# A change to a kernel

A Trainium2 kernel in Tile for eight cores. Each change is traced through the code before it is run; then its result is given, and at the end why.

## The inputs

From the reference program:

~~~python
D_MODEL = 2048
BATCH = 1
SEQ = 512
DEPTH = 1
N_MIXERS = 3
HEAD_DIM = 64
N_HEADS = D_MODEL // HEAD_DIM
N_KV = N_HEADS // 8
GQA_GROUP = N_HEADS // N_KV
Q_DIM = N_HEADS * HEAD_DIM
KV_DIM = N_KV * HEAD_DIM
ATTN_SCALE = HEAD_DIM ** -0.5
BLOCK = 128
SWA_WINDOW = 128
DIL_PATTERNS = ((128, 1), (512, 4), (2048, 16))
N_DIL = len(DIL_PATTERNS)
IDX_HEADS = 16
IDX_DIM = 64
TOPK_MAX = 256
D_FF = 256 * math.ceil(8 * D_MODEL / (3 * 256))
DEEPNORM_ALPHA = (2 * DEPTH) ** 0.25
DEEPNORM_BETA = (8 * DEPTH) ** -0.25
LN_EPS = 1e-5
A_IN = Q_DIM + 2 * KV_DIM
B_IN = N_DIL * (Q_DIM + 2 * KV_DIM)
C_SPLITS = (Q_DIM, Q_DIM + KV_DIM, Q_DIM + 2 * KV_DIM,
            Q_DIM + 2 * KV_DIM + IDX_HEADS * IDX_DIM,
            Q_DIM + 2 * KV_DIM + IDX_HEADS * IDX_DIM + IDX_DIM)
C_IN = C_SPLITS[-1] + IDX_HEADS
kernel_name = 'hybrid_swa_dilated_dsa_deepnorm'
_drawn_inputs = setup_float32
def setup_float32(seed: int = 0) -> dict:
    key = jax.random.key(0)
    ks = jax.random.split(key, 12)
    n_a, n_b, n_c = (_n_layers_of(m) for m in range(N_MIXERS))
    def nrm(k, shape, scale):
        return jax.random.normal(k, shape, jnp.float32) * scale
    out_scale = Q_DIM ** -0.5 * DEEPNORM_BETA
    return {
        'x': nrm(ks[0], (BATCH, SEQ, D_MODEL), 1.0),
        'a_w_in': nrm(ks[1], (n_a, D_MODEL, A_IN), D_MODEL ** -0.5),
        'a_sinks': nrm(ks[2], (n_a, N_HEADS), 0.5),
        'a_w_out': nrm(ks[3], (n_a, Q_DIM, D_MODEL), out_scale),
        'b_w_in': nrm(ks[4], (n_b, D_MODEL, B_IN), D_MODEL ** -0.5),
        'b_w_out': nrm(ks[5], (n_b, Q_DIM, D_MODEL), out_scale),
        'c_w_in': nrm(ks[6], (n_c, D_MODEL, C_IN), D_MODEL ** -0.5),
        'c_w_out': nrm(ks[7], (n_c, Q_DIM, D_MODEL), out_scale),
        'ln_g': 1.0 + nrm(ks[8], (DEPTH, 2, D_MODEL), 0.02),
        'ln_b': nrm(ks[9], (DEPTH, 2, D_MODEL), 0.02),
        'ffn_w_gate_up': nrm(ks[10], (DEPTH, D_MODEL, 2 * D_FF), D_MODEL ** -0.5),
        'ffn_w_down': nrm(ks[11], (DEPTH, D_FF, D_MODEL), D_FF ** -0.5 * DEEPNORM_BETA),
    }
def setup_float32(seed=0):
    import zlib
    import numpy as np
    out = dict(_drawn_inputs(seed))
    spreads = {}
    factors = {'a_sinks': 3.987}
    for name, (base, spread) in spreads.items():
        noise = np.random.default_rng([zlib.crc32(name.encode()), seed]).standard_normal(out[name].shape)
        drawn = base * np.exp(spread * noise) if base else spread * noise
        out[name] = __import__('jax').numpy.asarray(drawn.astype(out[name].dtype))
    for name, factor in factors.items():
        out[name] = (out[name] * factor).astype(out[name].dtype)
    return out
def setup_inputs():
    return {k: jnp.asarray(v).astype(jnp.bfloat16) for k, v in setup_float32(0).items()}
~~~

## The kernel

This version passes the check below.

~~~python
import numpy as np
import concourse.bass as bass
from concourse import mybir
BF = mybir.dt.bfloat16
F32 = mybir.dt.float32
A = mybir.AluOpType
F = mybir.ActivationFunctionType
AX = mybir.AxisListType
ALPHA = float(2.0 ** 0.25)
EPS = 1e-5
D = 2048
KC = 16
NQ = 4
ALL = [list(range(8))]
def input_shard_spec():
    eight = ("core_a", "core_b", "hbm")
    return {
        "a_sinks": (None, eight),
        "a_w_out": (None, None, eight),
        "ffn_w_down": (None, None, eight),
    }
def kernel(tc, ins, outs):
    with tc.manual_schedule():
        _body(tc, ins, outs)
def _body(tc, ins, outs):
    nc = tc.nc
    x, w_in, sinks = ins["x"], ins["a_w_in"], ins["a_sinks"]
    w_out, w_gu, w_dn = ins["a_w_out"], ins["ffn_w_gate_up"], ins["ffn_w_down"]
    ln_g, ln_b = ins["ln_g"], ins["ln_b"]
    out = outs[0]
    slopes_np = (2.0 ** (-8.0 * np.arange(1, 33) / 32)).astype(np.float32).reshape(8, 4)
    slopes_d = nc.inline_tensor(slopes_np, name="alibi_slopes")
    def bs(q):
        return slice(q * 128, (q + 1) * 128)
    def kp(ap):
        return ap.rearrange("(k p) c -> p k c", p=128)
    def after(inst, dep):
        tc.add_manual_dep(inst.ins, dep.ins.name, mybir.DependencyInfo(mybir.DependencyClass.Sync, mybir.DependencyReason.DATA), reason="load order")
    with (
        tc.sbuf_pool(name="w", bufs=1) as wp,
        tc.sbuf_pool(name="c", bufs=1) as cp,
        tc.sbuf_pool(name="t", bufs=2) as tp,
        tc.sbuf_pool(name="cc", bufs=1) as ccp,
        tc.psum_pool(name="ps", bufs=1) as pp,
    ):
        def ps(shape, dt, tag):
            return pp.tile(shape, dt, name="ps_" + tag, tag=tag, bufs={"tr": 2, "sc": 2, "mm": 3, "st": 1}[tag])
        oTa = ccp.tile([128, NQ * 2048], BF, name="oTa")
        oT = [oTa[:, 2048 * q:2048 * q + 2048].rearrange("p (r c f) -> p r c f", r=8, c=2) for q in range(NQ)]
        zT = ccp.tile([128, NQ, KC, 130], BF, name="zT")
        st = ccp.tile([128, 2, 8, 4], F32, name="st")
        hTa = ccp.tile([128, 40, 512], BF, name="hTa")
        hT = [hTa[:, 8 * j:8 * j + 8, :] for j in range(5)]
        x0T = hTa[:, 0:4, :].rearrange("p a (s c) -> p (a s) c", s=4)
        xaT = [None] + [hTa[:, 4 * q:4 * q + 4, :].rearrange("p a (g k t) -> p (a g) k t", g=2, t=16) for q in range(1, NQ)]
        hTt = ccp.tile([128, 8, 256], BF, name="hTt")
        st2 = ccp.tile([128, NQ, 8, 6], F32, name="st2")
        wkv = hTa[:, 36:40, :].rearrange("p a (s c) -> p (a s) c", s=4).rearrange("p (s k) c -> p s k c", k=2)
        yall = [oTa[:, 2048 * t:2048 * t + 2048].rearrange("p (r f) -> p r f", r=8) for t in range(NQ)]
        shared = [oTa[:], zT[:], st[:], hTa[:], hTt[:], st2[:]]
        with tc.collective(replica_groups=ALL, shared_outs=shared, sems=31) as cc:
            sems = list(cc.sems)
            def send(dst, src, pat, kind="repeat"):
                s = sems.pop(0)
                inc = cc.remote_dma_broadcast_einops(dst, src, remote_sem=s, **{kind: pat})
                cc.wait_inc(s, inc, acquire=[dst])
            def ld(o, i, eng=None):
                return (eng or nc.sync).dma_start(out=o, in_=i)
            front_cm = tc.sbuf_pool(name="front", bufs=1)
            fp = front_cm.__enter__()
            wq = fp.tile([128, KC, 256], BF, name="wq")
            wo = fp.tile([128, KC, 256], BF, name="wo")
            wg = wp.tile([128, KC, 640], BF, name="wg")
            wu = wp.tile([128, KC, 640], BF, name="wu")
            wt = wp.tile([128, KC, 256], BF, name="wt")
            wuf = wu[:].rearrange("p k c -> p (k c)")
            kvr = wuf[:, 0:1024].rearrange("p (k c) -> p k c", k=2)
            kvd = wuf[:, 1024:3072].rearrange("p (s k c) -> p s k c", s=8, k=2)
            wtf = wt[:].rearrange("p k c -> p (k c)")
            x0 = wtf[:, 0:2048]
            xo = wtf[0:48, 2048:4096]
            ld(x0, x[0, 0:128, :])
            sp = nc.sync.partition_id()
            ld(kvr, w_in[0, bass.ds(sp * 256, 256), 2048:2560].rearrange("(k p) c -> p k c", p=128))
            ld(xo, x[0, 128:512, :].rearrange("(t r) f -> t r f", r=8)[:, bass.ds(sp, 1), :].rearrange("t r f -> t (r f)"))
            for i in range(4):
                ld(wq[:, 4 * i:4 * i + 4, :], kp(w_in[0, 512 * i:512 * i + 512, bass.ds(sp * 256, 256)]))
            ap_ = nc.scalar.partition_id()
            slope = cp.tile([128, 4], F32, name="slope")
            ld(slope[:], slopes_d[bass.ds(ap_, 1), :].rearrange("a h -> (a h)").partition_broadcast(128), nc.scalar)
            sk_b = cp.tile([128, 4], BF, name="sk_b")
            ld(sk_b[:], sinks[0, :].partition_broadcast(128), nc.scalar)
            warm = cp.tile([128, 512], BF, name="warm")
            nc.vector.memset(warm[:], 0.0)
            ident_b = cp.tile([128, 128], BF, name="ident_b")
            nc.vector.memset(ident_b[:], 0.0)
            nc.gpsimd.affine_select(out=ident_b[:], in_=ident_b[:], compare_op=A.not_equal, fill=1.0, base=0, pattern=[[-1, 128]], channel_multiplier=1)
            ones_b = cp.tile([128, 128], BF, name="ones_b")
            nc.vector.memset(ones_b[:], 1.0)
            mhalf = cp.tile([128, 2], F32, name="mhalf")
            nc.vector.memset(mhalf[:], -0.5)
            dm = cp.tile([128, 256], F32, name="dm")
            nc.gpsimd.iota(dm[:], pattern=[[-1, 256]], base=128, channel_multiplier=1, allow_small_or_imprecise_dtypes=True)
            nc.gpsimd.affine_select(out=dm[:], in_=dm[:], compare_op=A.is_ge, fill=1e30, base=128, pattern=[[-1, 256]], channel_multiplier=1)
            nc.gpsimd.affine_select(out=dm[:], in_=dm[:], compare_op=A.is_ge, fill=1e30, base=-1, pattern=[[1, 256]], channel_multiplier=-1)
            bias = cp.tile([128, 4, 256], F32, name="bias")
            sink = cp.tile([128, 4], F32, name="sink")
            qT = cp.tile([128, 2, 512], BF, name="qT")
            kvT = cp.tile([128, 512], BF, name="kvT")
            kT2 = cp.tile([128, 512], BF, name="kT2")
            v = cp.tile([128, NQ, 64], BF, name="v")
            def xr(q, k):
                return x0T[:, k, :] if q == 0 else xaT[q][:, :, k, :]
            def xo_view(ap, q):
                return ap if q == 0 else ap.rearrange("p (t r) -> p r t", t=16)
            qps, kps, vps, att, pts, ptp, ops, ons, ots, sps = ({} for _ in range(10))
            marks = {}
            HO = [0, 2, 1, 3]
            def qproj0():
                p = [ps([128, 128], F32, "mm") for c in range(2)]
                for k in range(KC):
                    for c in range(2):
                        nc.tensor.matmul(p[c][:], lhsT=wq[:, k, c * 128:(c + 1) * 128], rhs=xr(0, k), start=(k == 0), stop=(k == KC - 1))
                for c in range(2):
                    nc.scalar.activation(out=qT[:, c, bs(0)], in_=p[c][:], func=F.Copy, scale=-0.125)
            def qproj(q, c):
                if c == 0:
                    qps[q] = ps([128, 2, 128], F32, "mm")
                for k in range(KC):
                    nc.tensor.matmul(xo_view(qps[q][:, c, :], q), lhsT=wq[:, k, c * 128:(c + 1) * 128], rhs=xr(q, k), start=(k == 0), stop=(k == KC - 1))
            def q_evac(q):
                nc.scalar.activation(out=qT[:, :, bs(q)], in_=qps[q][:], func=F.Copy, scale=-0.125)
            def kvproj(q):
                p = kps[q] = ps([128, 128], F32, "mm")
                for k in range(KC):
                    nc.tensor.matmul(xo_view(p[:], q), lhsT=wkv[:, k // 2, k % 2, :], rhs=xr(q, k), start=(k == 0), stop=(k == KC - 1))
            def kv_evac(q):
                nc.vector.tensor_copy(kvT[:, bs(q)], kps[q][:])
            def k_dup(q):
                nc.scalar.copy(kT2[64:128, bs(q)], kvT[0:64, bs(q)])
            def vtrans(q):
                vps[q] = ps([128, 64], BF, "st")
                nc.tensor.transpose(vps[q][:], kvT[64:128, bs(q)], ident_b[64:128, 64:128])
            def v_evac(q):
                nc.vector.tensor_copy(v[:, q, :], vps[q][:])
            class Att:
                pass
            def smm(n):
                a = att[n] = Att()
                a.k0 = 0 if n else 1
                a.W = (2 - a.k0) * 128
                ks = slice((n - 1 + a.k0) * 128, (n + 1) * 128)
                a.s = tp.tile([128, 4, 256], F32, name="s_sb")
                a.nm = tp.tile([128, 4], F32, name="nm")
                a.den = tp.tile([128, 4], F32, name="den")
                a.es = tp.tile([128, 4], F32, name="es")
                a.r = tp.tile([128, 4], F32, name="r")
                a.pb = tp.tile([128, 4, 256], BF, name="pb")
                a.ps = [ps([128, 2, 256], F32, "sc") for j in range(2)]
                for h in HO:
                    j = h % 2
                    nc.tensor.matmul(a.ps[j][:, h // 2, 0:a.W], lhsT=qT[64 * j:64 * j + 64, h // 2, bs(n)], rhs=(kT2 if j else kvT)[64 * j:64 * j + 64, ks], start=True, stop=True)
            def smin(n, i):
                a, h = att[n], HO[i]
                nc.vector.tensor_tensor_reduce(out=a.s[:, h, 0:a.W], in0=a.ps[h % 2][:, h // 2, 0:a.W], in1=bias[:, h, a.k0 * 128:256], scale=1.0,
                                               scalar=sink[:, h:h + 1], op0=A.add, op1=A.min, accum_out=a.nm[:, h:h + 1])
            def sexp(n, i):
                a, h = att[n], HO[i]
                nc.scalar.activation(out=a.pb[:, h, 0:a.W], in_=a.s[:, h, 0:a.W], func=F.Exp, scale=-1.0, bias=a.nm[:, h:h + 1], accum_out=a.den[:, h:h + 1])
            def es_sub(n):
                a = att[n]
                nc.vector.tensor_tensor(out=a.es[:], in0=a.nm[:], in1=sink[:], op=A.subtract)
            def es_exp(n):
                a = att[n]
                nc.scalar.activation(out=a.es[:], in_=a.es[:], func=F.Exp)
            def rcp(n):
                a = att[n]
                nc.vector.tensor_tensor(out=a.r[:], in0=a.den[:], in1=a.es[:], op=A.add)
                nc.vector.reciprocal(out=a.r[:], in_=a.r[:])
            def ptrans(n, kb):
                a = att[n]
                p = ptp[n, kb] = ps([128, 4, 128], BF, "tr")
                for h in HO:
                    nc.tensor.transpose(p[:, h, :], a.pb[:, h, (kb - a.k0) * 128:(kb - a.k0 + 1) * 128], ident_b[:])
            def pt_evac(n, kb):
                pts[n, kb] = tp.tile([128, 4, 128], BF, name=f"pt{kb}")
                (nc.scalar.copy if kb else nc.vector.tensor_copy)(pts[n, kb][:], ptp[n, kb][:])
            def pv(n):
                k0 = att[n].k0
                p = ops[n] = ps([128, 4, 64], F32, "st")
                for h in range(4):
                    for kb in range(k0, 2):
                        nc.tensor.matmul(p[:, h, :], lhsT=pts[n, kb][:, h, :], rhs=v[:, n - 1 + kb, :], start=(kb == k0), stop=(kb == 1))
            def o_norm(n):
                ons[n] = tp.tile([128, 4, 64], BF, name="on")
                nc.vector.tensor_tensor(out=ons[n][:], in0=ops[n][:], in1=att[n].r[:].unsqueeze(2).to_broadcast([128, 4, 64]), op=A.mult)
            def otrans(n):
                ots[n] = ps([128, 2, 128], BF, "st")
                for c in range(2):
                    nc.tensor.transpose(ots[n][:, c, :], ons[n][:, 2 * c:2 * c + 2, :].rearrange("p h d -> p (h d)"), ident_b[:])
            oos = {}
            def o_evac(n):
                oos[n] = tp.tile([128, 2, 128], BF, name="oo")
                marks["oo", n] = nc.scalar.copy(oos[n][:], ots[n][:])
            def o_send(n):
                send(oT[n], oos[n][:], "R p c f -> S p R c f")
            vpid = nc.vector.partition_id()
            bc = cp.tile([128, NQ, 2, 128], F32, name="bc")
            ax1 = cp.tile([128, NQ, 2, 128], BF, name="ax1")
            zk = [cp.tile([128, 2, 128], BF, name=f"zk{q}") for q in range(NQ)]
            gbc = cp.tile([128, 36], F32, name="gbc")
            gba = cp.tile([128, 4], F32, name="gba")
            ops_ = {}
            def outproj(q, c):
                if c == 0:
                    ops_[q] = ps([128, 2, 128], F32, "mm")
                p = ops_[q]
                if True:
                    for k in range(KC):
                        nc.tensor.matmul(p[:, c, :], lhsT=wo[:, k, c * 128:(c + 1) * 128], rhs=oT[q][:, k // 2, k % 2, :], start=(k == 0), stop=(k == KC - 1))
            z2s = {}
            zgs = {}
            sos = {}
            def zpost(q):
                p = ops_[q]
                z = zk[q]
                if q == 0:
                    nc.vector.scalar_tensor_tensor(out=z[:], in0=x0T[:, bass.ds(vpid * 2, 2), :], scalar=ALPHA, in1=p[:], op0=A.mult, op1=A.add)
                else:
                    for c in range(2):
                        nc.vector.scalar_tensor_tensor(out=z[:, c, :].rearrange("p (t r) -> p r t", t=16), in0=xaT[q][:, :, bass.ds(vpid * 2 + c, 1), :].rearrange("p r k t -> p r (k t)"),
                                                       scalar=ALPHA, in1=p[:, c, :].rearrange("p (t r) -> p r t", t=16), op0=A.mult, op1=A.add)
                zg = tp.tile([128, 2, 128], BF, name="zg")
                for c in range(2):
                    marks["z", q] = nc.vector.tensor_scalar(out=zg[:, c, :], in0=z[:, c, :], scalar1=gbc[:, 32 + c:33 + c], scalar2=None, op0=A.mult)
                zgs[q] = zg
            def z_send(q):
                send(zT[:, q, :, 0:128].rearrange("p (r c) f -> p r c f", c=2), zgs[q][:], "R p c f -> S p R c f")
            def z_square(q):
                z = zk[q]
                z2s[q] = tp.tile([128, 2, 128], BF, name="z2")
                if q < 2:
                    nc.gpsimd.tensor_tensor(out=z2s[q][:], in0=z[:], in1=z[:], op=A.mult)
                else:
                    nc.scalar.activation(out=z2s[q][:], in_=z[:], func=F.Square)
            def stats(q):
                z, z2 = zk[q], z2s[q]
                sp_ = sps[q] = ps([128, 2], F32, "sc" if q < 2 else "mm")
                for c in range(2):
                    nc.tensor.matmul(sp_[:, 0:1], lhsT=z[:, c, :], rhs=ones_b[:, 0:1], start=(c == 0), stop=(c == 1))
                for c in range(2):
                    nc.tensor.matmul(sp_[:, 1:2], lhsT=z2[:, c, :], rhs=ones_b[:, 0:1], start=(c == 0), stop=(c == 1))
            def s_evac(q):
                if q % 2 == 0:
                    sos[q // 2] = tp.tile([128, 4], F32, name="so")
                marks["s", q] = nc.vector.tensor_copy(sos[q // 2][:, 2 * (q % 2):2 * (q % 2) + 2], sps[q][:])
            def s_send(q):
                send(st[:, q // 2], sos[q // 2][:], "R p f -> S p R f")
            dgs = {}
            def ln1(q):
                mv = tp.tile([128, 2, 2], F32, name="mv")
                nc.vector.tensor_reduce(out=mv[:], in_=st[:, q // 2].rearrange("p r (q f) -> p q f r", f=2), axis=AX.X, op=A.add)
                nc.vector.tensor_scalar(out=mv[:], in0=mv[:], scalar1=1.0 / D, scalar2=None, op0=A.mult)
                t = tp.tile([128, 2], F32, name="t1")
                nc.vector.tensor_tensor(out=t[:], in0=mv[:, :, 0], in1=mv[:, :, 0], op=A.mult)
                rs = tp.tile([128, 2], F32, name="rs1")
                nc.vector.scalar_tensor_tensor(out=rs[:], in0=mv[:, :, 1], scalar=EPS, in1=t[:], op0=A.add, op1=A.subtract)
                nc.gpsimd.tensor_tensor(out=mv[:, :, 1], in0=rs[:], in1=mhalf[:], op=A.pow)
                hi = tp.tile([128, 2, 2], BF, name="hi")
                nc.vector.tensor_copy(hi[:], mv[:])
                lo = tp.tile([128, 2, 2], F32, name="lo")
                nc.vector.tensor_tensor(out=lo[:], in0=mv[:], in1=hi[:], op=A.subtract)
                hif = tp.tile([128, 2, 2], F32, name="hif")
                nc.vector.tensor_copy(hif[:], hi[:])
                for qq in range(2):
                    dg = tp.tile([128, 2, 2, 128], BF, name="dg")
                    for a, src in enumerate((hif, lo)):
                        for i in range(2):
                            nc.vector.tensor_scalar(out=dg[:, a, i, :], in0=ident_b[:], scalar1=src[:, qq, i:i + 1], scalar2=None, op0=A.mult)
                    dgs[q + qq] = dg
            def ln1_bc(q0):
                for q in (q0, q0 + 1):
                    dg = dgs[q]
                    p = ps([128, 2, 128], F32, "tr")
                    for a in range(2):
                        nc.tensor.matmul(p[:], lhsT=ones_b[:], rhs=dg[:, a], start=(a == 0), stop=(a == 1))
                    nc.scalar.copy(bc[:, q], p[:])
            def resid(q):
                for c in range(2):
                    t2 = tp.tile([128, 128], F32, name="t2")
                    nc.gpsimd.tensor_tensor(out=t2[:], in0=zk[q][:, c, :], in1=bc[:, q, 0, :], op=A.subtract)
                    nc.gpsimd.tensor_tensor(out=t2[:], in0=t2[:], in1=bc[:, q, 1, :], op=A.mult)
                    nc.gpsimd.tensor_scalar(out=ax1[:, q, c, :], in0=t2[:], scalar1=gba[:, c:c + 1], scalar2=gba[:, 2 + c:3 + c], op0=A.mult, op1=A.add)
            csb = cp.tile([128, 12, 2], F32, name="csb")
            csrc = {}
            ups = {}
            def up(w, j, i, hf, tag, qs=(0, 1)):
                if 0 in qs:
                    ups[j, i, hf] = ps([128, 258], F32, tag)
                p = ups[j, i, hf]
                n0 = 130 if hf == 0 else 128
                for qq in qs:
                    q = hf * 2 + qq
                    N = 130 if q == 0 else 128
                    o0 = n0 if qq else 0
                    for k in range(KC):
                        nc.tensor.matmul(p[:, o0:o0 + N], lhsT=w[:, k, j * 128:(j + 1) * 128], rhs=zT[:, q, k, 0:N], start=(k == 0), stop=(k == KC - 1))
                if hf == 0:
                    csrc[2 * j + i] = p
                    return bass.AP(tensor=p[:].tensor, offset=p[:].offset, ap=[p[:].ap[0], [130, 2], [1, 128]])
                return p[:, 0:256].rearrange("p (q t) -> p q t", t=128)
            def evac(j, pg, pu, mu, rstd, hout):
                vals = []
                for i, ps_ in ((0, pg), (1, pu)):
                    p = csrc.pop(2 * j + i, None)
                    if p is not None:
                        nc.vector.tensor_scalar(out=csb[:, 2 * j + i, 0:1], in0=p[:, 128:129], scalar1=-1.0, scalar2=None, op0=A.mult)
                        nc.vector.tensor_copy(csb[:, 2 * j + i, 1:2], p[:, 129:130])
                    a = tp.tile([128, 256], F32, name=f"ev{i}")
                    av = a[:].rearrange("p (q t) -> p q t", t=128)
                    nc.vector.scalar_tensor_tensor(out=av, in0=mu, scalar=csb[:, 2 * j + i, 0:1], in1=ps_, op0=A.mult, op1=A.add)
                    nc.vector.tensor_tensor(out=av, in0=av, in1=rstd, op=A.mult)
                    vals.append(a)
                sg = tp.tile([128, 256], F32, name="sg")
                nc.scalar.activation(out=sg[:], in_=vals[0][:], func=F.Silu, bias=csb[:, 2 * j, 1:2])
                return nc.vector.scalar_tensor_tensor(out=hout, in0=vals[1][:], scalar=csb[:, 2 * j + 1, 1:2], in1=sg[:], op0=A.add, op1=A.mult)
            hjs = {}
            def evac_own(j, hf, pg, pu):
                if hf == 0:
                    hjs[j] = tp.tile([128, 512], BF, name="hj", bufs=3)
                marks["h", j] = evac(j, pg, pu, bc[:, 2 * hf:2 * hf + 2, 0, :], bc[:, 2 * hf:2 * hf + 2, 1, :], hjs[j][:, hf * 256:(hf + 1) * 256])
                if hf == 1:
                    send(hT[j], hjs[j][:], "R p f -> S p R f")
            def warmup(n):
                p = ps([128, 512], F32, "mm")
                for i in range(n):
                    nc.tensor.matmul(p[:], lhsT=warm[:, 0:128], rhs=warm[:], start=True, stop=True)
            warmup(6)
            for hf in range(2):
                p = ps([128, 8, 128], BF, "tr")
                for k in range(8):
                    kk = hf * 8 + k
                    nc.tensor.transpose(p[:, k, :], x0[:, kk * 128:(kk + 1) * 128], ident_b[:])
                if hf == 0:
                    nc.vector.tensor_copy(x0T[:, 0:8, :], p[:])
                else:
                    nc.scalar.copy(x0T[:, 8:16, :], p[:])
            for kk in range(2):
                for part in range(2):
                    o = kvd[:, :, kk, part * 64:part * 64 + 64].rearrange("p (g b) c -> p g b c", b=2)
                    i = kvr[:, kk, part * 256:part * 256 + 256].rearrange("p (g c) -> p g c", g=4).unsqueeze(2).to_broadcast([128, 4, 2, 64])
                    marks["kv"] = nc.vector.tensor_copy(o, i)
            send(wkv, kvd, "R p S k c -> S p R k c", kind="rearrange")
            xow = cp.tile([128, 3, 16, 16], BF, name="xow")
            p = ps([128, 16, 64], BF, "st")
            for k in range(16):
                nc.tensor.transpose(p[:, k, 0:48], xo[:, k * 128:(k + 1) * 128], ident_b[0:48, 0:48])
            for q in range(1, NQ):
                (nc.scalar.copy if q == 3 else nc.vector.tensor_copy)(xow[:, q - 1], p[:, :, 16 * q - 16:16 * q])
            xsend = lambda q: send(xaT[q].rearrange("p r k t -> p r (k t)"), xow[:, q - 1].rearrange("p k t -> p (k t)"), "R p f -> S p R f")
            xsend(1)
            xsend(2)
            xsend(3)
            nc.vector.tensor_scalar(out=sink[:], in0=sk_b[:], scalar1=-1.0, scalar2=None, op0=A.mult)
            for h in range(4):
                nc.vector.tensor_scalar(out=bias[:, h, :], in0=dm[:], scalar1=slope[:, h:h + 1], scalar2=None, op0=A.mult)
            gbr = cp.tile([36, 128], BF, name="gbr")
            ld(gbr[0:16, :], ln_g[0, 0, :].rearrange("(k p) -> k p", p=128))
            ld(gbr[16:32, :], ln_b[0, 0, :].rearrange("(k p) -> k p", p=128))
            ld(gbr[32:34, :], ln_g[0, 0, bass.ds(sp * 256, 256)].rearrange("(k p) -> k p", p=128))
            ld(gbr[34:36, :], ln_b[0, 0, bass.ds(sp * 256, 256)].rearrange("(k p) -> k p", p=128))
            for i in range(2):
                l = ld(wo[:, 8 * i:8 * i + 8, :], kp(w_out[0, 1024 * i:1024 * i + 1024, :]))
                after(l, marks["kv"])
            ld(wg[:, :, 0:256], kp(w_gu[0, :, bass.ds(sp * 640, 256)]))
            def load_wu(i, dep):
                after(ld(wu[:, 8 * i:8 * i + 8, 0:256], kp(w_gu[0, 1024 * i:1024 * i + 1024, bass.ds(sp * 640 + 5632, 256)])), dep)
            warmup(5)
            gbp = []
            def gb_trans():
                gbp.append(ps([128, 36], BF, "st"))
                nc.tensor.transpose(gbp[0][:], gbr[:], ident_b[0:36, 0:36])
            def gb_evac():
                nc.vector.tensor_copy(gbc[:], gbp[0][:])
                nc.vector.tensor_scalar(out=gba[:], in0=gbc[:, 32:36], scalar1=ALPHA, scalar2=None, op0=A.mult)
                nc.vector.tensor_copy(zT[:, 0, :, 128:130], gbc[:, 0:32].rearrange("p (t k) -> p k t", t=2))
            qproj0()
            kvproj(0)
            kv_evac(0)
            qproj(1, 0)
            k_dup(0)
            smm(0)
            vtrans(0)
            qproj(1, 1)
            smin(0, 0)
            smin(0, 1)
            sexp(0, 0)
            v_evac(0)
            smin(0, 2)
            sexp(0, 1)
            smin(0, 3)
            kvproj(1)
            sexp(0, 2)
            es_sub(0)
            sexp(0, 3)
            es_exp(0)
            q_evac(1)
            ptrans(0, 1)
            kv_evac(1)
            kvproj(2)
            rcp(0)
            pt_evac(0, 1)
            k_dup(1)
            vtrans(1)
            smm(1)
            v_evac(1)
            kv_evac(2)
            qproj(3, 0)
            smin(1, 0)
            k_dup(2)
            smin(1, 1)
            sexp(1, 0)
            smin(1, 2)
            kvproj(3)
            sexp(1, 1)
            smin(1, 3)
            sexp(1, 2)
            es_sub(1)
            sexp(1, 3)
            pv(0)
            kv_evac(3)
            qproj(3, 1)
            o_norm(0)
            k_dup(3)
            es_exp(1)
            rcp(1)
            ptrans(1, 0)
            q_evac(3)
            ptrans(1, 1)
            pt_evac(1, 0)
            vtrans(3)
            smm(3)
            pt_evac(1, 1)
            v_evac(3)
            otrans(0)
            qproj(2, 0)
            smin(3, 0)
            o_evac(0)
            load_wu(0, marks["oo", 0])
            smin(3, 1)
            o_send(0)
            sexp(3, 0)
            smin(3, 2)
            sexp(3, 1)
            pv(1)
            smin(3, 3)
            qproj(2, 1)
            sexp(3, 2)
            o_norm(1)
            sexp(3, 3)
            es_sub(3)
            es_exp(3)
            otrans(1)
            q_evac(2)
            ptrans(3, 0)
            rcp(3)
            o_evac(1)
            load_wu(1, marks["oo", 1])
            ptrans(3, 1)
            pt_evac(3, 0)
            smm(2)
            o_send(1)
            pt_evac(3, 1)
            gb_trans()
            outproj(0, 0)
            smin(2, 0)
            gb_evac()
            sexp(2, 0)
            smin(2, 1)
            vtrans(2)
            outproj(0, 1)
            v_evac(2)
            sexp(2, 1)
            smin(2, 2)
            smin(2, 3)
            sexp(2, 2)
            pv(3)
            zpost(0)
            sexp(2, 3)
            outproj(1, 0)
            o_norm(3)
            z_send(0)
            z_square(0)
            es_sub(2)
            ptrans(2, 0)
            es_exp(2)
            rcp(2)
            ptrans(2, 1)
            otrans(3)
            pt_evac(2, 0)
            stats(0)
            pt_evac(2, 1)
            outproj(1, 1)
            s_evac(0)
            o_evac(3)
            o_send(3)
            pv(2)
            zpost(1)
            up(wu, 0, 1, 0, "sc", [0])
            o_norm(2)
            z_send(1)
            z_square(1)
            otrans(2)
            up(wg, 0, 0, 0, "mm", [0])
            o_evac(2)
            o_send(2)
            stats(1)
            outproj(3, 0)
            s_evac(1)
            s_send(1)
            ln1(0)
            u0 = up(wu, 0, 1, 0, "sc", [1])
            outproj(2, 0)
            outproj(3, 1)
            outproj(2, 1)
            zpost(3)
            z_square(3)
            z_send(3)
            g0 = up(wg, 0, 0, 0, "mm", [1])
            zpost(2)
            z_square(2)
            z_send(2)
            ln1_bc(0)
            evac_own(0, 0, g0, u0)
            g1 = up(wg, 1, 0, 0, "st")
            for q in (2, 3):
                stats(q)
                s_evac(q)
            s_send(3)
            u1 = up(wu, 1, 1, 0, "sc")
            ln1(2)
            evac_own(1, 0, g1, u1)
            for w, o in ((wg, 0), (wu, 5632)):
                for kh in range(2):
                    l = ld(w[:, 8 * kh:8 * kh + 8, 256:640], kp(w_gu[0, 1024 * kh:1024 * kh + 1024, bass.ds(sp * 640 + (o + 256), 384)]))
                    after(l, marks["s", 3])
            for i in range(2):
                ld(wt[:, :, 128 * i:128 * i + 128], kp(w_gu[0, :, bass.ds((sp // 2) * 128 + (5120 + 5632 * i), 128)]))
            g2 = cp.tile([128, 256], BF, name="g2")
            ld(g2[:], ln_g[0, 1, bass.ds(sp * 256, 256)].partition_broadcast(128))
            b2 = cp.tile([128, 256], BF, name="b2")
            ld(b2[:], ln_b[0, 1, bass.ds(sp * 256, 256)].partition_broadcast(128))
            for j in range(2):
                g = up(wg, j, 0, 1, "mm")
                u = up(wu, j, 1, 1, "sc")
                if j == 0:
                    ln1_bc(2)
                evac_own(j, 1, g, u)
                if j == 0:
                    thalf = ap_ % 2
                    zh0 = oTa[:, 0:KC * 130].rearrange("p (k f) -> p k f", k=KC)
                    zh = [zh0[:, :, 0:128], oTa[:, KC * 130:KC * 258].rearrange("p (k f) -> p k f", k=KC)]
                    nc.scalar.copy(zh0[:, :, 128:130], zT[:, 0, :, 128:130])
                    for qq in range(2):
                        nc.scalar.copy(zh[qq], zT[:, bass.ds(thalf * 2 + qq, 1), :, 0:128].rearrange("p q k f -> p (q k) f"))
            front_cm.__exit__(None, None, None)
            with tc.sbuf_pool(name="back", bufs=1, reuse_waits="tile") as bp:
                wd = bp.tile([128, 44, 256], BF, name="wd")
                for i in range(4):
                    l = ld(wd[:, i * 11:(i + 1) * 11, :], kp(w_dn[0, i * 1408:(i + 1) * 1408, :]))
                    after(l, marks["h", 1])
                resid(0)
                resid(1)
                def own(j):
                    for hf in range(2):
                        tag = "mm" if hf == 0 else "sc"
                        g = up(wg, j, 0, hf, tag)
                        u = up(wu, j, 1, hf, tag)
                        evac_own(j, hf, g, u)
                own(2)
                resid(2)
                resid(3)
                ht = tp.tile([128, 256], BF, name="ht")
                vhalf = vpid % 2
                pss = []
                for i in range(2):
                    p = ps([128, 258], F32, "mm")
                    for k in range(KC):
                        nc.tensor.matmul(p[:, 0:130], lhsT=wt[:, k, i * 128:(i + 1) * 128], rhs=zh0[:, k, :], start=(k == 0), stop=(k == KC - 1))
                    for k in range(KC):
                        nc.tensor.matmul(p[:, 130:258], lhsT=wt[:, k, i * 128:(i + 1) * 128], rhs=zh[1][:, k, :], start=(k == 0), stop=(k == KC - 1))
                    nc.vector.tensor_scalar(out=csb[:, 10 + i, 0:1], in0=p[:, 128:129], scalar1=-1.0, scalar2=None, op0=A.mult)
                    nc.vector.tensor_copy(csb[:, 10 + i, 1:2], p[:, 129:130])
                    pss.append(bass.AP(tensor=p[:].tensor, offset=p[:].offset, ap=[p[:].ap[0], [130, 2], [1, 128]]))
                evac(5, pss[0], pss[1], bc[:, bass.ds(vhalf * 2, 2), 0, :], bc[:, bass.ds(vhalf * 2, 2), 1, :], ht[:])
                send(hTt[:], ht[:], "R p f -> S p R f")
                own(3)
                own(4)
                epst = cp.tile([128, 1], F32, name="epst")
                nc.vector.memset(epst[:], EPS)
                nc.scalar.activation(out=epst[0:1, :], in_=epst[0:1, :], func=F.Sqrt)
                nc.vector.memset(epst[:], EPS)
                dps = {}
                def down(t, js, first, last):
                    if first:
                        dps[t] = ps([128, 256], F32, "tr" if t < 2 else "mm")
                    p = dps[t]
                    mms = []
                    for j in js:
                        if j == 5:
                            mms += [(hTt[:, 2 * i + t // 2, (t % 2) * 128:(t % 2) * 128 + 128], wd[:, 40 + i, :], p[:]) for i in range(4)]
                            mms += [(ax1[:, t, c, :], ident_b[:], p[:, c * 128:(c + 1) * 128]) for c in range(2)]
                        else:
                            mms += [(hT[j][:, r, bs(t)], wd[:, 5 * r + j, :], p[:]) for r in range(8)]
                    for i, (l_, r_, o_) in enumerate(mms):
                        nc.tensor.matmul(o_, lhsT=l_, rhs=r_, start=(first and i == 0), stop=(last and i == len(mms) - 1), skip_group_check=True)
                fin = {}
                def fin1(t):
                    s6 = tp.tile([128, 6], F32, name="s6")
                    nc.vector.bn_stats(out=s6[:], in_=dps[t][:])
                    send(st2[:, t], s6[:], "R p f -> S p R f")
                def fin2(t):
                    p = dps[t]
                    mv = tp.tile([128, 2], F32, name="mv2")
                    nc.vector.bn_aggr(out=mv[:], in_=st2[:, t].rearrange("p r f -> p (r f)"))
                    sd = tp.tile([128, 1], F32, name="sd")
                    nc.scalar.activation(out=sd[:], in_=mv[:, 1:2], func=F.Sqrt, bias=epst[:])
                    y1 = tp.tile([128, 256], F32, name="y1")
                    nc.vector.scalar_tensor_tensor(out=y1[:], in0=p[:], scalar=mv[:, 0:1], in1=g2[:], op0=A.subtract, op1=A.mult)
                    nc.vector.reciprocal(out=sd[:], in_=sd[:])
                    y2 = tp.tile([128, 256], BF, name="y2")
                    nc.vector.scalar_tensor_tensor(out=y2[:], in0=y1[:], scalar=sd[:], in1=b2[:], op0=A.mult, op1=A.add)
                    n = 32 if t == 3 else 128
                    for a in range(128 // n):
                        rows = slice(n * a, n * a + n)
                        send(yall[t][rows], y2[rows, :], "R p f -> S p R f")
                        nc.sync.dma_start(out=out[0, t * 128 + rows.start:t * 128 + rows.stop, :], in_=yall[t][rows].rearrange("p r f -> p (r f)"))
                early = [0, 1, 2, 5, 3]
                down(0, early, True, False)
                down(1, early, True, False)
                down(0, [4], False, True)
                fin1(0)
                down(1, [4], False, True)
                fin1(1)
                fin2(0)
                down(2, early + [4], True, True)
                fin2(1)
                fin1(2)
                fin2(2)
                down(3, early + [4], True, True)
                fin1(3)
                fin2(3)
~~~

## The check

Each version is built for the chip and then run in the instruction-level simulator with its race detector on. The run must end, and the outputs must be finite and agree with the reference within bounds. A version can fail by a data race, a semaphore race, a deadlock, NaN or inf, wrong values, a read of memory that it has not written, or a refusal by the build. The simulator fills memory that was never written with NaN and refuses most reads of bytes that still belong to an earlier tile. Tile gives a tile its slot at its first write; tiles of one tag take their slots in the order in which the code first writes them, while other ready work may be reordered; a deadlock over slots is found when the kernel is built.

## Change 1, to the kernel above

~~~diff
--- before.py
+++ after.py
@@ -56,6 +56,7 @@
         hTt = ccp.tile([128, 8, 256], BF, name="hTt")
         st2 = ccp.tile([128, NQ, 8, 6], F32, name="st2")
         wkv = hTa[:, 36:40, :].rearrange("p a (s c) -> p (a s) c", s=4).rearrange("p (s k) c -> p s k c", k=2)
+        kvx = [hTa[:, 32 + q, :].rearrange("p (r f) -> p r f", r=8) for q in range(NQ)]
         yall = [oTa[:, 2048 * t:2048 * t + 2048].rearrange("p (r f) -> p r f", r=8) for t in range(NQ)]
         shared = [oTa[:], zT[:], st[:], hTa[:], hTt[:], st2[:]]
         with tc.collective(replica_groups=ALL, shared_outs=shared, sems=31) as cc:
@@ -64,8 +65,13 @@
                 s = sems.pop(0)
                 inc = cc.remote_dma_broadcast_einops(dst, src, remote_sem=s, **{kind: pat})
                 cc.wait_inc(s, inc, acquire=[dst])
+            hsem, hinc, hacq = sems.pop(0), [0], []
+            def hsend(dst, src):
+                hinc[0] += cc.remote_dma_broadcast_einops(dst, src, remote_sem=hsem, repeat="R p f -> S p R f")
+                hacq.append(dst)
             def ld(o, i, eng=None):
                 return (eng or nc.sync).dma_start(out=o, in_=i)
+            tpid = nc.tensor.partition_id()
             front_cm = tc.sbuf_pool(name="front", bufs=1)
             fp = front_cm.__enter__()
             wq = fp.tile([128, KC, 256], BF, name="wq")
@@ -86,6 +92,7 @@
             for i in range(4):
                 ld(wq[:, 4 * i:4 * i + 4, :], kp(w_in[0, 512 * i:512 * i + 512, bass.ds(sp * 256, 256)]))
             ap_ = nc.scalar.partition_id()
+            vpid = nc.vector.partition_id()
             slope = cp.tile([128, 4], F32, name="slope")
             ld(slope[:], slopes_d[bass.ds(ap_, 1), :].rearrange("a h -> (a h)").partition_broadcast(128), nc.scalar)
             sk_b = cp.tile([128, 4], BF, name="sk_b")
@@ -130,14 +137,27 @@
                     nc.tensor.matmul(xo_view(qps[q][:, c, :], q), lhsT=wq[:, k, c * 128:(c + 1) * 128], rhs=xr(q, k), start=(k == 0), stop=(k == KC - 1))
             def q_evac(q):
                 nc.scalar.activation(out=qT[:, :, bs(q)], in_=qps[q][:], func=F.Copy, scale=-0.125)
+            kvh = {}
+            half = tpid % 2
+            vpair = vpid // 2
+            apair = ap_ // 2
             def kvproj(q):
-                p = kps[q] = ps([128, 128], F32, "mm")
+                p = kps[q] = ps([128, 64], F32, "mm")
                 for k in range(KC):
-                    nc.tensor.matmul(xo_view(p[:], q), lhsT=wkv[:, k // 2, k % 2, :], rhs=xr(q, k), start=(k == 0), stop=(k == KC - 1))
+                    if q == 0:
+                        o, r = p[:], x0T[:, k, bass.ds(half * 64, 64)]
+                    else:
+                        o, r = p[:].rearrange("p (t r) -> p r t", t=8), xaT[q][:, :, k, bass.ds(half * 8, 8)]
+                    nc.tensor.matmul(o, lhsT=wkv[:, k // 2, k % 2, :], rhs=r, start=(k == 0), stop=(k == KC - 1))
+            def kv_half(q):
+                kvh[q] = tp.tile([128, 64], BF, name="kvh", bufs=4)
+                marks["kvh", q] = nc.vector.tensor_copy(kvh[q][:], kps[q][:])
+            def kv_send(q):
+                send(kvx[q], kvh[q][:], "R p f -> S p R f")
             def kv_evac(q):
-                nc.vector.tensor_copy(kvT[:, bs(q)], kps[q][:])
+                nc.vector.tensor_copy(kvT[:, bs(q)].rearrange("p (r f) -> p r f", r=2), kvx[q][:, bass.ds(vpair * 2, 2), :])
             def k_dup(q):
-                nc.scalar.copy(kT2[64:128, bs(q)], kvT[0:64, bs(q)])
+                nc.scalar.copy(kT2[64:128, bs(q)].rearrange("p (r f) -> p r f", r=2), kvx[q][0:64, bass.ds(apair * 2, 2), :])
             def vtrans(q):
                 vps[q] = ps([128, 64], BF, "st")
                 nc.tensor.transpose(vps[q][:], kvT[64:128, bs(q)], ident_b[64:128, 64:128])
@@ -162,7 +182,7 @@
                     nc.tensor.matmul(a.ps[j][:, h // 2, 0:a.W], lhsT=qT[64 * j:64 * j + 64, h // 2, bs(n)], rhs=(kT2 if j else kvT)[64 * j:64 * j + 64, ks], start=True, stop=True)
             def smin(n, i):
                 a, h = att[n], HO[i]
-                nc.vector.tensor_tensor_reduce(out=a.s[:, h, 0:a.W], in0=a.ps[h % 2][:, h // 2, 0:a.W], in1=bias[:, h, a.k0 * 128:256], scale=1.0,
+                marks["min", n, i] = nc.vector.tensor_tensor_reduce(out=a.s[:, h, 0:a.W], in0=a.ps[h % 2][:, h // 2, 0:a.W], in1=bias[:, h, a.k0 * 128:256], scale=1.0,
                                                scalar=sink[:, h:h + 1], op0=A.add, op1=A.min, accum_out=a.nm[:, h:h + 1])
             def sexp(n, i):
                 a, h = att[n], HO[i]
@@ -176,7 +196,7 @@
             def rcp(n):
                 a = att[n]
                 nc.vector.tensor_tensor(out=a.r[:], in0=a.den[:], in1=a.es[:], op=A.add)
-                nc.vector.reciprocal(out=a.r[:], in_=a.r[:])
+                marks["rcp", n] = nc.vector.reciprocal(out=a.r[:], in_=a.r[:])
             def ptrans(n, kb):
                 a = att[n]
                 p = ptp[n, kb] = ps([128, 4, 128], BF, "tr")
@@ -204,7 +224,6 @@
                 marks["oo", n] = nc.scalar.copy(oos[n][:], ots[n][:])
             def o_send(n):
                 send(oT[n], oos[n][:], "R p c f -> S p R c f")
-            vpid = nc.vector.partition_id()
             bc = cp.tile([128, NQ, 2, 128], F32, name="bc")
             ax1 = cp.tile([128, NQ, 2, 128], BF, name="ax1")
             zk = [cp.tile([128, 2, 128], BF, name=f"zk{q}") for q in range(NQ)]
@@ -330,7 +349,10 @@
                     hjs[j] = tp.tile([128, 512], BF, name="hj", bufs=3)
                 marks["h", j] = evac(j, pg, pu, bc[:, 2 * hf:2 * hf + 2, 0, :], bc[:, 2 * hf:2 * hf + 2, 1, :], hjs[j][:, hf * 256:(hf + 1) * 256])
                 if hf == 1:
-                    send(hT[j], hjs[j][:], "R p f -> S p R f")
+                    if j < 4:
+                        hsend(hT[j], hjs[j][:])
+                    else:
+                        send(hT[j], hjs[j][:], "R p f -> S p R f")
             def warmup(n):
                 p = ps([128, 512], F32, "mm")
                 for i in range(n):
@@ -359,8 +381,6 @@
                 (nc.scalar.copy if q == 3 else nc.vector.tensor_copy)(xow[:, q - 1], p[:, :, 16 * q - 16:16 * q])
             xsend = lambda q: send(xaT[q].rearrange("p r k t -> p r (k t)"), xow[:, q - 1].rearrange("p k t -> p (k t)"), "R p f -> S p R f")
             xsend(1)
-            xsend(2)
-            xsend(3)
             nc.vector.tensor_scalar(out=sink[:], in0=sk_b[:], scalar1=-1.0, scalar2=None, op0=A.mult)
             for h in range(4):
                 nc.vector.tensor_scalar(out=bias[:, h, :], in0=dm[:], scalar1=slope[:, h:h + 1], scalar2=None, op0=A.mult)
@@ -369,12 +389,12 @@
             ld(gbr[16:32, :], ln_b[0, 0, :].rearrange("(k p) -> k p", p=128))
             ld(gbr[32:34, :], ln_g[0, 0, bass.ds(sp * 256, 256)].rearrange("(k p) -> k p", p=128))
             ld(gbr[34:36, :], ln_b[0, 0, bass.ds(sp * 256, 256)].rearrange("(k p) -> k p", p=128))
-            for i in range(2):
-                l = ld(wo[:, 8 * i:8 * i + 8, :], kp(w_out[0, 1024 * i:1024 * i + 1024, :]))
-                after(l, marks["kv"])
-            ld(wg[:, :, 0:256], kp(w_gu[0, :, bass.ds(sp * 640, 256)]))
+            def load_wo(i, dep):
+                after(ld(wo[:, 4 * i:4 * i + 4, :], kp(w_out[0, 512 * i:512 * i + 512, :])), dep)
+            def load_wg(i, dep):
+                after(ld(wg[:, 4 * i:4 * i + 4, 0:256], kp(w_gu[0, 512 * i:512 * i + 512, bass.ds(sp * 640, 256)])), dep)
             def load_wu(i, dep):
-                after(ld(wu[:, 8 * i:8 * i + 8, 0:256], kp(w_gu[0, 1024 * i:1024 * i + 1024, bass.ds(sp * 640 + 5632, 256)])), dep)
+                after(ld(wu[:, 4 * i:4 * i + 4, 0:256], kp(w_gu[0, 512 * i:512 * i + 512, bass.ds(sp * 640 + 5632, 256)])), dep)
             warmup(5)
             gbp = []
             def gb_trans():
@@ -386,150 +406,170 @@
                 nc.vector.tensor_copy(zT[:, 0, :, 128:130], gbc[:, 0:32].rearrange("p (t k) -> p k t", t=2))
             qproj0()
             kvproj(0)
+            kv_half(0)
+            load_wo(0, marks["kvh", 0])
+            kv_send(0)
+            kvproj(1)
+            xsend(2)
+            qproj(1, 0)
+            kv_half(1)
+            kv_send(1)
             kv_evac(0)
-            qproj(1, 0)
             k_dup(0)
             smm(0)
             vtrans(0)
             qproj(1, 1)
             smin(0, 0)
+            load_wo(1, marks["min", 0, 0])
             smin(0, 1)
             sexp(0, 0)
             v_evac(0)
             smin(0, 2)
+            xsend(3)
+            k_dup(1)
+            kv_evac(1)
+            gb_trans()
+            smin(0, 3)
+            kvproj(2)
+            q_evac(1)
+            gb_evac()
+            sexp(0, 2)
+            smm(1)
+            sexp(0, 3)
+            kv_half(2)
+            load_wo(2, marks["kvh", 2])
+            load_wo(3, marks["kvh", 2])
+            es_sub(0)
+            vtrans(1)
+            kv_send(2)
             sexp(0, 1)
-            smin(0, 3)
-            kvproj(1)
-            sexp(0, 2)
-            es_sub(0)
-            sexp(0, 3)
+            qproj(2, 0)
+            v_evac(1)
+            smin(1, 0)
             es_exp(0)
-            q_evac(1)
+            smin(1, 1)
+            load_wg(0, marks["min", 1, 1])
+            sexp(1, 0)
             ptrans(0, 1)
-            kv_evac(1)
-            kvproj(2)
+            smin(1, 2)
+            sexp(1, 1)
+            qproj(2, 1)
+            smin(1, 3)
+            load_wg(1, marks["min", 1, 3])
+            pt_evac(0, 1)
+            es_sub(1)
+            kv_evac(2)
+            k_dup(2)
             rcp(0)
-            pt_evac(0, 1)
-            k_dup(1)
-            vtrans(1)
-            smm(1)
-            v_evac(1)
-            kv_evac(2)
-            qproj(3, 0)
-            smin(1, 0)
-            k_dup(2)
-            smin(1, 1)
-            sexp(1, 0)
-            smin(1, 2)
+            sexp(1, 2)
+            pv(0)
             kvproj(3)
-            sexp(1, 1)
-            smin(1, 3)
-            sexp(1, 2)
-            es_sub(1)
+            o_norm(0)
+            q_evac(2)
             sexp(1, 3)
-            pv(0)
-            kv_evac(3)
-            qproj(3, 1)
-            o_norm(0)
-            k_dup(3)
+            smm(2)
+            kv_half(3)
+            kv_send(3)
             es_exp(1)
-            rcp(1)
+            otrans(0)
             ptrans(1, 0)
-            q_evac(3)
+            smin(2, 0)
+            load_wg(2, marks["min", 2, 0])
+            o_evac(0)
             ptrans(1, 1)
             pt_evac(1, 0)
-            vtrans(3)
-            smm(3)
+            o_send(0)
+            sexp(2, 0)
+            vtrans(2)
+            qproj(3, 0)
+            smin(2, 1)
             pt_evac(1, 1)
-            v_evac(3)
-            otrans(0)
-            qproj(2, 0)
-            smin(3, 0)
-            o_evac(0)
-            load_wu(0, marks["oo", 0])
-            smin(3, 1)
-            o_send(0)
-            sexp(3, 0)
-            smin(3, 2)
-            sexp(3, 1)
-            pv(1)
-            smin(3, 3)
-            qproj(2, 1)
-            sexp(3, 2)
-            o_norm(1)
-            sexp(3, 3)
-            es_sub(3)
-            es_exp(3)
-            otrans(1)
-            q_evac(2)
-            ptrans(3, 0)
-            rcp(3)
-            o_evac(1)
-            load_wu(1, marks["oo", 1])
-            ptrans(3, 1)
-            pt_evac(3, 0)
-            smm(2)
-            o_send(1)
-            pt_evac(3, 1)
-            gb_trans()
-            outproj(0, 0)
-            smin(2, 0)
-            gb_evac()
-            sexp(2, 0)
-            smin(2, 1)
-            vtrans(2)
-            outproj(0, 1)
             v_evac(2)
+            rcp(1)
             sexp(2, 1)
             smin(2, 2)
+            pv(1)
             smin(2, 3)
+            load_wg(3, marks["min", 2, 3])
             sexp(2, 2)
-            pv(3)
+            qproj(3, 1)
+            o_norm(1)
+            sexp(2, 3)
+            es_sub(2)
+            es_exp(2)
+            otrans(1)
+            rcp(2)
+            q_evac(3)
+            outproj(0, 0)
+            o_evac(1)
+            load_wu(0, marks["oo", 1])
+            load_wu(1, marks["oo", 1])
+            kv_evac(3)
+            k_dup(3)
+            o_send(1)
+            smm(3)
+            ptrans(2, 0)
+            smin(3, 0)
+            vtrans(3)
+            ptrans(2, 1)
+            v_evac(3)
+            outproj(0, 1)
+            smin(3, 1)
+            pt_evac(2, 1)
+            pt_evac(2, 0)
+            sexp(3, 1)
+            smin(3, 2)
+            sexp(3, 0)
+            pv(2)
             zpost(0)
-            sexp(2, 3)
             outproj(1, 0)
-            o_norm(3)
+            sexp(3, 2)
+            o_norm(2)
             z_send(0)
             z_square(0)
-            es_sub(2)
-            ptrans(2, 0)
-            es_exp(2)
-            rcp(2)
-            ptrans(2, 1)
+            smin(3, 3)
+            otrans(2)
+            outproj(1, 1)
+            o_evac(2)
+            load_wu(2, marks["oo", 2])
+            es_sub(3)
+            sexp(3, 3)
+            o_send(2)
+            es_exp(3)
+            rcp(3)
+            ptrans(3, 0)
+            stats(0)
+            zpost(1)
+            ptrans(3, 1)
+            up(wg, 0, 0, 0, "mm", [0])
+            pt_evac(3, 1)
+            pt_evac(3, 0)
+            z_square(1)
+            s_evac(0)
+            pv(3)
+            stats(1)
+            z_send(1)
+            outproj(2, 0)
+            s_evac(1)
+            load_wu(3, marks["s", 1])
+            o_norm(3)
+            s_send(1)
+            ln1(0)
             otrans(3)
-            pt_evac(2, 0)
-            stats(0)
-            pt_evac(2, 1)
-            outproj(1, 1)
-            s_evac(0)
+            outproj(2, 1)
             o_evac(3)
             o_send(3)
-            pv(2)
-            zpost(1)
+            g0 = up(wg, 0, 0, 0, "mm", [1])
+            zpost(2)
+            z_square(2)
             up(wu, 0, 1, 0, "sc", [0])
-            o_norm(2)
-            z_send(1)
-            z_square(1)
-            otrans(2)
-            up(wg, 0, 0, 0, "mm", [0])
-            o_evac(2)
-            o_send(2)
-            stats(1)
+            z_send(2)
             outproj(3, 0)
-            s_evac(1)
-            s_send(1)
-            ln1(0)
             u0 = up(wu, 0, 1, 0, "sc", [1])
-            outproj(2, 0)
             outproj(3, 1)
-            outproj(2, 1)
             zpost(3)
             z_square(3)
             z_send(3)
-            g0 = up(wg, 0, 0, 0, "mm", [1])
-            zpost(2)
-            z_square(2)
-            z_send(2)
             ln1_bc(0)
             evac_own(0, 0, g0, u0)
             g1 = up(wg, 1, 0, 0, "st")
@@ -593,8 +633,9 @@
                     nc.vector.tensor_copy(csb[:, 10 + i, 1:2], p[:, 129:130])
                     pss.append(bass.AP(tensor=p[:].tensor, offset=p[:].offset, ap=[p[:].ap[0], [130, 2], [1, 128]]))
                 evac(5, pss[0], pss[1], bc[:, bass.ds(vhalf * 2, 2), 0, :], bc[:, bass.ds(vhalf * 2, 2), 1, :], ht[:])
-                send(hTt[:], ht[:], "R p f -> S p R f")
+                hsend(hTt[:], ht[:])
                 own(3)
+                cc.wait_inc(hsem, hinc[0], acquire=hacq)
                 own(4)
                 epst = cp.tile([128, 1], F32, name="epst")
                 nc.vector.memset(epst[:], EPS)
~~~

### Trace

1. The diff, hunk by hunk.
 - `kvx`: four views on `hTa` planes 32..35.
 - `hsem`, `hinc`, `hacq`, `hsend`: one semaphore shared by several broadcasts. `tpid` on TensorE.
 - `vpid` moves earlier.
 - `kvproj` projects 64 tokens into a [128, 64] "mm" tile. `kv_half`, `kv_send`: new tag "kvh", bufs=4. `kv_evac` and `k_dup` read `kvx`.
 - `smin` and `rcp` set marks.
 - `evac_own` uses `hsend` for j < 4; `hTt` uses it too, with one wait after `own(3)`.
 - `xsend(2)`, `xsend(3)` move later. `wo`, `wg`, `wu` load in four pieces under new marks.
 - The attention sequence is reordered; block 2 comes before block 3.

2. Does `sems=31` still suffice? Old pops: wkv 1, x 3, o 4, z 4, s 2, h 5, hTt 1, st2 4, y 3+4 = 31. New: `hsem` 1, wkv 1, x 3, kv 4, o 4, z 4, s 2, `hT[4]` 1, st2 4, y 7 = 31. The last pop finds a semaphore.

3. Can the wait on `hsem` be met early? Broadcasts on it are h0, h1, h2, hTt, h3, each adding its return value to `hinc[0]`. The only wait is `cc.wait_inc(hsem, hinc[0], acquire=hacq)`, after all five. It asks for the full sum, so no subset can meet it; the Trainium skill's warning on two DMAs sharing a semaphore concerns intermediate values. `hacq` names `hT[0..3]` and `hTt`; their only readers, in `down`, are traced later.

4. Do `kvx` bytes collide? `x0T` has planes 0..3, `xaT[1..3]` 4..15, `wkv` 36..39, `hT[4]` 32..39. Only `hT[4]` overlaps `kvx`. A peer sends `hT[4]` after it has bc for quarters 2 and 3, which needs this core's `s_send(3)`. That follows `zpost(3)`, hence outproj(3), hence all peers' `o_send(3)`; this core's comes from `smm(3)`, which read what `kv_evac(3)` and `k_dup(3)` wrote. Earlier quarters likewise. The h0 and h1 writes over `x0T` and `xaT` follow all four `zpost` reads by the same chain.

5. Token layout. For q=0, half h takes columns 64h..64h+63 of `x0T`. For q=1, row token is 8t+r; `xaT[q][:, :, k, ds(half*8, 8)]` is [128, 8 r, 8 t], and the output viewed "p (t r) -> p r t" with t=8 is [128, 8, 8], tokens 64h + 8t + r in order. Core r fills slot r of `kvx[q]`. `kvd` duplicates each KV head g to cores 2g and 2g+1, so slots 2g, 2g+1 hold the two halves of one head; `vpair*2` and `apair*2` select them. Core 5: half 1, pair 2, slots 4 and 5. The largest slice start is 6 of 8, in bounds. Rounding to bf16 happens once, as before.

6. Operands. The matmul's rhs is an SBUF bf16 view with a register offset along the free dim; partitions stay in dim 0. A register offset on TensorE is new in this kernel, and the printed lines show no rule against it. ScalarE reads partitions 0..63 and writes 64..127, as the old `k_dup` did. `kv_half` reads PSUM on VectorE.

7. "mm", three slots, in first-write order: warmup s0, warmup s1, q0a s2, q0b s0, kv0 s1, kv1 s2, q1 s0, kv2 s1 (after `kv_half(0)`), q2 s2 (after `kv_half(1)`), kv3 s0 (after `q_evac(1)`), q3 s1 (after `kv_half(2)`), op0 s2 (after `q_evac(2)`), op1 s0 (after `kv_half(3)`), g0 s1 (after `q_evac(3)`), op2 s2 (after `zpost(0)`), op3 s0 (after `zpost(1)`), stats 2 s2 (after `zpost(2)`), stats 3 s0 (after `zpost(3)`). Every displaced tile's last reader precedes, so no cycle forms.

8. "st", one slot: vtrans 0, gb_trans, vtrans 1, pv 0, otrans 0, vtrans 2, pv 1, otrans 1, vtrans 3, pv 2, otrans 2, pv 3, otrans 3, g1. Each evacuation stands before the next writer: `gb_evac()` precedes `vtrans(1)`, `v_evac(2)` precedes `pv(1)`, `o_evac(2)` precedes `pv(3)`.

9. "sc": `smin(0, 3)` precedes `smm(1)`, `smin(1, 3)` precedes `smm(2)`, `smin(2, 3)` precedes `smm(3)`, `smin(3, 3)` precedes `stats(0)`. u0 takes a slot after `s_evac(0)`; u1 after `s_evac(1)`. "tr": ptrans(1, 1) needs `pt_evac(0, 1)`, which is earlier; pairs 2 and 3 also drain first.

10. Values before use. `smm(1)` follows q_evac, kv_evac and k_dup of 1; `smm(2)` and `smm(3)` likewise. Block 0's exps run 0, 2, 3, 1, all before `ptrans(0, 1)` and `rcp(0)`. Block 3's run 1, 0, 2, 3, all before `rcp(3)` and `ptrans(3, 0)`. `xsend(2)` precedes `kvproj(2)` and `qproj(2, 0)`; `xsend(3)` precedes `kvproj(3)`. Each `outproj(q, 0)` follows `o_send(q)`.

11. Two-slot tiles: `sexp(2, 0)` needs pb of 0, read by `ptrans(0, 1)` earlier; r of 2 follows `o_norm(0)`; pt1 of 2 follows `pv(0)`; z2 of 2 follows `stats(0)`; zg of 2 follows `z_send(0)`. All close. hj of 3 reuses hj of 0, whose reader is the h0 broadcast, traced earlier; how its local read completes is not printed, but it does not rest on the receive wait.

12. Loads. `wo` pieces 0..3 are traced before `outproj(0, 0)`; `wg` piece 3, rows 12..15, before the first `up(wg...)`; `wu` piece 3 before `up(wu...)`. The `wu` pieces overwrite `kvr`/`kvd`, whose readers were traced long before. Marks "kvh", "min", "oo" and "s" are each set before use.

13. Space in bytes per partition, 32-byte padding: shared 79104, weights 49152, back 22528 (front is 16384), constants 22720, temporaries 34688 + 3072 + kvh 512. Sum 211776 against 224 KiB − 16 KiB, about 212,800, leaving about 1,000. It fits.

14. No fault was found in the printed lines. The riskiest new access is the remote write of `hT[4]` over `kvx`, closed by `smm(3)` feeding `o_send(3)` on every core. Remaining doubts are the TensorE register operand and the narrow space margin. The forecast is that the check passes.

Verdict before the run: it passes the check (chance of passing: 83 in 100).

### Result

The version passed the check.

## Why change 1 passed

A near version read memory that it had not written, or went out of bounds:

~~~text
concourse.bass_interp.WorkerFailure: Worker process crashed during simulation: 1 (exit code 1), 2 (exit code 1), 3 (exit code 1), 4 (exit code 1), 5 (exit code 1), 6 (exit code 1), 7 (exit code 1), 8 (exit code 1)
Worker 1 raised RuntimeError: Attempt to read data for sbuf tensor kvT_169 (id: 27) accessed memory that's partially uninitialized
(The other workers' errors are in this exception's `raised`, and on stderr.)
~~~

From that version to this one (the hunks that bear on the fault; one other is left out):

~~~diff
--- before.py
+++ after.py
@@ -425,146 +424,147 @@
             smin(0, 1)
             sexp(0, 0)
+            v_evac(0)
             smin(0, 2)
+            xsend(3)
+            k_dup(1)
+            kv_evac(1)
+            gb_trans()
+            smin(0, 3)
             kvproj(2)
             q_evac(1)
-            smin(0, 3)
-            sexp(0, 1)
-            vtrans(0)
-            xsend(3)
-            kv_evac(1)
-            qproj(2, 0)
-            k_dup(1)
+            gb_evac()
+            sexp(0, 2)
+            smm(1)
+            sexp(0, 3)
             kv_half(2)
             load_wo(2, marks["kvh", 2])
-            sexp(0, 2)
-            v_evac(0)
+            load_wo(3, marks["kvh", 2])
             es_sub(0)
+            vtrans(1)
             kv_send(2)
+            sexp(0, 1)
+            qproj(2, 0)
+            v_evac(1)
+            smin(1, 0)
             es_exp(0)
-            sexp(0, 3)
-            vtrans(1)
-            smm(1)
+            smin(1, 1)
+            load_wg(0, marks["min", 1, 1])
+            sexp(1, 0)
+            ptrans(0, 1)
+            smin(1, 2)
+            sexp(1, 1)
+            qproj(2, 1)
+            smin(1, 3)
+            load_wg(1, marks["min", 1, 3])
+            pt_evac(0, 1)
+            es_sub(1)
+            kv_evac(2)
+            k_dup(2)
             rcp(0)
-            load_wo(3, marks["rcp", 0])
-            ptrans(0, 1)
-            smin(1, 0)
-            load_wg(0, marks["min", 1, 0])
-            qproj(2, 1)
-            pt_evac(0, 1)
-            smin(1, 1)
-            sexp(1, 0)
-            smin(1, 2)
-            load_wg(1, marks["min", 1, 2])
-            kvproj(3)
-            sexp(1, 1)
-            v_evac(1)
-            smin(1, 3)
             sexp(1, 2)
             pv(0)
-            kv_evac(2)
-            qproj(3, 0)
-            es_sub(1)
+            kvproj(3)
+            o_norm(0)
+            q_evac(2)
+            sexp(1, 3)
+            smm(2)
             kv_half(3)
-            load_wg(2, marks["kvh", 3])
-            q_evac(2)
-            o_norm(0)
             kv_send(3)
             es_exp(1)
-            sexp(1, 3)
-            k_dup(2)
             otrans(0)
-            rcp(1)
             ptrans(1, 0)
+            smin(2, 0)
+            load_wg(2, marks["min", 2, 0])
             o_evac(0)
-            load_wg(3, marks["oo", 0])
-            load_wu(0, marks["oo", 0])
-            smm(2)
+            ptrans(1, 1)
             pt_evac(1, 0)
             o_send(0)
+            sexp(2, 0)
             vtrans(2)
-            k_dup(3)
-            ptrans(1, 1)
-            smin(2, 0)
-            qproj(3, 1)
+            qproj(3, 0)
+            smin(2, 1)
             pt_evac(1, 1)
             v_evac(2)
-            smin(2, 1)
-            sexp(2, 0)
+            rcp(1)
+            sexp(2, 1)
             smin(2, 2)
             pv(1)
             smin(2, 3)
+            load_wg(3, marks["min", 2, 3])
+            sexp(2, 2)
+            qproj(3, 1)
+            o_norm(1)
+            sexp(2, 3)
+            es_sub(2)
+            es_exp(2)
+            otrans(1)
+            rcp(2)
             q_evac(3)
-            sexp(2, 2)
-            o_norm(1)
+            outproj(0, 0)
+            o_evac(1)
+            load_wu(0, marks["oo", 1])
+            load_wu(1, marks["oo", 1])
+            kv_evac(3)
+            k_dup(3)
+            o_send(1)
             smm(3)
-            kv_evac(3)
-            sexp(2, 3)
-            otrans(1)
-            outproj(0, 0)
+            ptrans(2, 0)
             smin(3, 0)
-            o_evac(1)
-            load_wu(1, marks["oo", 1])
-            load_wu(2, marks["oo", 1])
-            smin(3, 1)
-            sexp(2, 1)
-            o_send(1)
-            smin(3, 2)
-            sexp(3, 1)
             vtrans(3)
-            ptrans(2, 0)
-            smin(3, 3)
-            sexp(3, 2)
             ptrans(2, 1)
             v_evac(3)
             outproj(0, 1)
-            es_sub(3)
+            smin(3, 1)
+            pt_evac(2, 1)
             pt_evac(2, 0)
-            pt_evac(2, 1)
-            es_sub(2)
-            es_exp(2)
-            es_exp(3)
+            sexp(3, 1)
+            smin(3, 2)
             sexp(3, 0)
-            rcp(2)
             pv(2)
             zpost(0)
-            load_wu(3, marks["z", 0])
-            sexp(3, 3)
             outproj(1, 0)
+            sexp(3, 2)
             o_norm(2)
             z_send(0)
             z_square(0)
+            smin(3, 3)
+            otrans(2)
+            outproj(1, 1)
+            o_evac(2)
+            load_wu(2, marks["oo", 2])
+            es_sub(3)
+            sexp(3, 3)
+            o_send(2)
+            es_exp(3)
             rcp(3)
             ptrans(3, 0)
-            otrans(2)
+            stats(0)
+            zpost(1)
             ptrans(3, 1)
+            up(wg, 0, 0, 0, "mm", [0])
+            pt_evac(3, 1)
             pt_evac(3, 0)
-            o_evac(2)
-            outproj(1, 1)
-            pt_evac(3, 1)
-            o_send(2)
+            z_square(1)
+            s_evac(0)
             pv(3)
-            zpost(1)
-            stats(0)
-            up(wg, 0, 0, 0, "mm", [0])
-            s_evac(0)
+            stats(1)
+            z_send(1)
+            outproj(2, 0)
+            s_evac(1)
+            load_wu(3, marks["s", 1])
             o_norm(3)
-            z_send(1)
-            z_square(1)
+            s_send(1)
+            ln1(0)
             otrans(3)
-            up(wu, 0, 1, 0, "sc", [0])
+            outproj(2, 1)
             o_evac(3)
             o_send(3)
-            outproj(2, 0)
-            stats(1)
-            outproj(2, 1)
-            s_evac(1)
-            s_send(1)
-            ln1(0)
-            u0 = up(wu, 0, 1, 0, "sc", [1])
+            g0 = up(wg, 0, 0, 0, "mm", [1])
             zpost(2)
             z_square(2)
+            up(wu, 0, 1, 0, "sc", [0])
+            z_send(2)
             outproj(3, 0)
-            z_send(2)
-            g0 = up(wg, 0, 0, 0, "mm", [1])
+            u0 = up(wu, 0, 1, 0, "sc", [1])
             outproj(3, 1)
             zpost(3)
~~~

The order that the near version broke is the hand-written one of `kv_evac(q)`, `k_dup(q)` and `smm(q)`. `smm(3)` reads `ks = slice((n - 1 + a.k0) * 128, (n + 1) * 128)`, columns 256 to 511 of `kvT` and `kT2`. Columns 384 to 511 of `kvT` are written only by `kv_evac(3)`.

In this version `kv_evac(3)`, `k_dup(3)`, `o_send(1)` and `smm(3)` stand in that order, so the matmul depends on the write. That write reads `kvx[3]`, the buffer `kv_send(3)` names in `acquire=[dst]`, so it waits for the peers' halves.

The near version had `o_norm(1)`, `smm(3)`, `kv_evac(3)`. A read placed ahead of the write gets no dependency on it; the write must instead follow the read. `k_dup(3)` already stood earlier, which fits the message naming `kvT` and not `kT2`. "Partially uninitialized" fits too: 256 to 383 came from `kv_evac(2)`, the rest from nobody. The message names no instruction, but `smm(3)` is the only `kvT` read in that listing placed before its writer, and with that order its columns 384 to 511 cannot have been written.

The deciding rule comes from the code's order and the message. The kernel before the change also wrote `kv_evac(3)` and `k_dup(3)` ahead of `smm(3)`.

The trace in hindsight. The forecast was right. Step 10 decided it: "`smm(2)` and `smm(3)` likewise" follow their evacuations, the order the near version broke. Step 8's list leaves out the first "st" tile, the transposes of `xo`; its three copies into `xow` stand before `vtrans(0)`, so its conclusion holds. Recounts agree: 31 semaphores, 211776 bytes, about 1,000 left.

Step 14 ranked the `hT[4]` write over `kvx` as riskiest; the near version's failure came from `smm(3)` and `kv_evac(3)` instead.

The pass settles, for build and simulator, the open doubts about the TensorE register operand of step 6 and the narrow space of step 13. Step 11 left the local read of the h0 broadcast unprinted; this run met no race there. A chip run is not run.

To carry over. When a hand-ordered instruction list is reshuffled, check for each block that every tile column a matmul reads, such as the newest 128 of `kvT`, is written by a line placed above it. Dependencies follow the written order, so a read placed first never waits for the write.
